# A change to a kernel

A Trainium2 kernel in Tile. Each change is traced through the code before it is run; then its result is given, and at the end why.

## The inputs

From the reference program:

~~~python
D_MODEL = 1024
BATCH = 1
SEQ = 256
DEPTH = 2
ATT_HEADS = 8
ATT_HEAD_DIM = 64
ATT_WIDTH = ATT_HEADS * ATT_HEAD_DIM
IDX_HEADS = 4
IDX_DIM = 64
TOPK_MAX = 256
Q_BLOCK = 128
M_HEADS = 4
M_HEAD_DIM = 128
M_WIDTH = M_HEADS * M_HEAD_DIM
CHUNK = 128
CONV_K = 4
D_FF = 2816
ROPE_THETA = 10000.0
EPS = 1e-6
IN_SIZES = (ATT_WIDTH, ATT_HEAD_DIM, ATT_HEAD_DIM, IDX_HEADS * IDX_DIM, IDX_DIM, IDX_HEADS, 2 * M_WIDTH, M_WIDTH, M_WIDTH, M_HEADS, M_HEADS)
IN_COLS = ATT_WIDTH + 2 * ATT_HEAD_DIM + IDX_HEADS * IDX_DIM + IDX_DIM + IDX_HEADS + 4 * M_WIDTH + 2 * M_HEADS
HEAD_DIM = 64
BLOCK_Q = 128
NEG_INF = -1e30
NORM_EPS = 1e-6
DA_HEADS = 4
DA_QK = DA_HEADS * 2 * HEAD_DIM
DA_V = DA_HEADS * 2 * HEAD_DIM
GRID_W = 64
NA_HEADS = 4
NA_WIDTH = NA_HEADS * HEAD_DIM
NA_WIN_ROWS = 8
NA_WIN_COLS = 16
DIL_CONFIGS = ((128, 1), (512, 4), (2048, 16))
DIL_GROUPS = 3
DIL_HEADS = 4
DIL_WIDTH = DIL_GROUPS * DIL_HEADS * HEAD_DIM
DIL_OUT = DIL_HEADS * HEAD_DIM
def setup_inputs(seed=0):
    out = dict(first_inputs(seed))
    for name, value in second_inputs(seed + 1).items():
        if name != "x":
            out[name + "_2"] = value
    return out
def setup_inputs(seed=0):
    import zlib
    import numpy as np
    out = dict(_drawn_inputs(seed))
    spreads = {}
    factors = {'conv_b': 3.434,
     'q_norm': 4.907,
     'k_norm': 5.29,
     'm_norm': 2.984,
     'ffn2_norm': 2.941,
     'mix_norm_g_2': 8.0,
     'ffn_norm_g_2': 4.126,
     'da_lambda_2': 5.318,
     'da_subln_g_2': 8.0,
     'na_rpb_2': 8.0,
     'router_group_b_2': 8.0,
     'router_expert_b_2': 6.783,
     'final_norm_g_2': 2.836}
    for name, (base, spread) in spreads.items():
        noise = np.random.default_rng([zlib.crc32(name.encode()), seed]).standard_normal(out[name].shape)
        drawn = base * np.exp(spread * noise) if base else spread * noise
        out[name] = jnp.asarray(drawn.astype(out[name].dtype))
    for name, factor in factors.items():
        out[name] = (out[name] * factor).astype(out[name].dtype)
    return out
~~~

## The kernel

This version passes the check below. Parts that the changes do not touch are left out, as marked.

~~~python
# ... lines 1 to 5 stand in the diff
from concourse import mybir
F32 = mybir.dt.float32
F32R = mybir.dt.float32r
AF = mybir.ActivationFunctionType
ALU = mybir.AluOpType
S = 256
D = 1024
KT = 8
DFF = 2816
EPS = 1e-6
RING = 5
SPL = 4
BIG = 7
LA = 2
ADA_STEPS = 2 * KT + 4
# ... lines 21 to 68 left out
    return bass.AP(tensor=t.tensor, offset=t.offset + off, ap=[list(d) for d in dims])
class Ctx:
    pass
def setup(es, tc, aps):
# ... lines 73 to 75 left out
    es.enter_context(tc.manual_schedule())
    c.const = es.enter_context(tc.tile_pool(name="const", bufs=1))
    c.ring = es.enter_context(tc.tile_pool(name="ring", bufs=RING))
# ... lines 79 to 96 stand in the diff
    cv = lambda n: t[:, CO[n][1]:CO[n][1] + CO[n][2]]
    if i == 0:
        c.ident = cv("ident")
# ... lines 100 to 113 left out
def mm(c, out, lhsT, rhs, start, stop):
    c.nc.tensor.matmul(out, lhsT, rhs, start=start, stop=stop, skip_group_check=True)
class WStream:
    def __init__(self, c, items):
        self.c, self.items = c, items
        self.ready, self.loaded, self.pos = [], [], 0
        self.then, self.end = None, len(items)
# ... lines 121 to 132 left out
    def fill(self, n):
        nc = self.c.nc
        while len([r for r in self.ready if type(r) is tuple]) < n and (self.loaded or self.pos < self.end):
            if not self.loaded:
                self.load()
            raw, a, b, step = self.loaded.pop(0)
            if not step:
                self.ready.append(raw)
                continue
            for r in range(0, a, step):
                o, e = r * b, step * b
                pair = self.c.spl.tile([128, 2048], F32R, name="pair")
                hi, lo = pair[:, 0:1024], pair[:, 1024:2048]
                nc.scalar.copy(hi[:, :e], raw[:, o:o + e])
                nc.vector.tensor_sub(lo[:, :e], raw[:, o:o + e], hi[:, :e])
                self.ready.append((hi, lo))
    def get(self):
        self.fill(LA + 1)
        return self.ready.pop(next(i for i, r in enumerate(self.ready) if type(r) is tuple))
    def get_raw(self):
        n = LA + 1
        while all(type(r) is tuple for r in self.ready):
            self.fill(n)
            n += 1
        return self.ready.pop(next(i for i, r in enumerate(self.ready) if type(r) is not tuple))
class Side:
    def __init__(self):
        self.tasks = []
    def add(self, g):
        self.tasks.append(g)
        return g
    def tick(self, n=1):
        for _ in range(n):
# ... lines 166 to 171 left out
        while self.tasks if g is None else g in self.tasks:
            self.tick()
def pipe(units, width=2):
    units, active, free = list(units), [], True
# ... lines 176 to 188 left out
def sum_squares(c, eng, ssum, sqs):
    nc = c.nc
    for b in range(4):
        sq = ssum if b == 0 else sqs[b % len(sqs)]
        nc.scalar.square(sq, c.x[:, 2 * b:2 * b + 2])
# ... lines 194 to 218 stand in the diff
    nc.scalar.copy(r, p[:, :S])
    return rc, r
def ffn_items(wg, wu, wd, extra=()):
# ... lines 222 to 225 left out
    for p in range(np_):
        out += [gu(wg, p), gu(wu, p)]
        if p:
            out.append(dn(p - 1))
    out.append(dn(np_ - 1))
    n, total = ADA_STEPS * (len(extra) // KT), 2 * len(out) - 3
    for r in reversed(range(len(extra))):
        step = (r // KT) * ADA_STEPS + 2 * (r % KT)
# ... lines 234 to 245 stand in the diff
        count = 0
        def tick():
            nonlocal count
            total = 6 * NP - 3
            for _ in range(min(n_extra, n_extra * (count + 1) // total) - min(n_extra, n_extra * count // total)):
                next(extra, None)
            count += 1
# ... lines 253 to 259 stand in the diff
                    for kk in range(4):
                        k = half * 4 + kk
                        for f in range(2):
                            o = t[:, f * 256:(f + 1) * 256]
                            w = slice(kk * 256 + f * 128, kk * 256 + f * 128 + 128)
                            mm(c, o, hi[:, w], c.xh[:, k], k == 0 and f == 0, False)
                            mm(c, o, hi[:, w], c.xl[:, k], False, False)
# ... lines 267 to 273 stand in the diff
            nc.vector.tensor_mul(v(gt), v(gp), rb)
            nc.scalar.activation(gt, gt, AF.Silu)
            ut = pool.tile([128, 512], F32, name="ut", bufs=1)
            nc.vector.tensor_mul(v(ut), v(up), rb)
            nc.vector.tensor_mul(ut, ut, gt)
            hh = pool.tile([128, 512], F32R, name="hh")
            hl = pool.tile([128, 512], F32R, name="hl")
            nc.scalar.copy(hh, ut)
            nc.vector.tensor_sub(hl, ut, hh)
            hs[p] = (hh, hl)
        def down(p):
            hh, hl = hs.pop(p)
            for f in range(2):
                hi, lo = ws.get()
                sl = slice(f * 256, f * 256 + 256)
                for m in range(8):
                    o = acc[m // 2][:, (m % 2) * 256:(m % 2) * 256 + 256]
# ... lines 291 to 314 stand in the diff
P1 = dict(gate_b=(0, 8), qn=(8, 64), qns=(72, 64), kn=(136, 64), kns=(200, 64), m_norm=(264, 512),
          conv_w=(776, 32), conv_b=(808, 8))
P1W = 816
def mixer1_items(w, wif, wout):
    out = []
    rows = lambda h: slice(h * 512, h * 512 + 512)
# ... lines 321 to 331 left out
def proj_tok(c, ws, ncols, tick, done=None):
    ps = [c.bank("wk") for _ in range(2)]
    for j in range(4):
        hi, lo = ws.get()
# ... lines 336 to 348 left out
def proj_feat(c, ws, tick, done=None):
    p = c.bank("wk")
    per, nk, xh, xl = 4, KT, c.xh, c.xl
    for j in range(2):
        hi, lo = ws.get()
        for kk in range(per):
            k = j * per + kk
            for f in range(2):
# ... lines 357 to 360 left out
                mm(c, o, lo[:, w], xh[:, k], False, k == nk - 1)
        if j and done:
            done(p)
        tick()
    return p
def pe_t(c, out, in_):
    n = in_.shape[0]
    c.nc.tensor.transpose(out, in_, c.ident[:n, :n])
# ... lines 369 to 393 stand in the diff
        tI = T([128, 4, S], "tI")
        qT = T([128, 4, S], "qT")
# ... lines 396 to 398 left out
        def index():
            z = tb[:, :, 128:448].rearrange("p t (h d) -> p t h d", d=64)
            ra = T4((2, 5, 64)).rearrange("p (t h d) -> p t h d", t=2, h=5)
# ... lines 402 to 540 left out
        hs = T([128, 2, 4], "hs")
        att = T([128, 4, S], "att")
# ... lines 543 to 619 left out
        at = side.add(attention())
# ... lines 621 to 682 left out
        def mlstm_out(t):
# ... lines 684 to 710 left out
            for h in range(4):
                o = hn[:, t, h * 128:h * 128 + 128]
                nc.scalar.activation(o, nus[h // 2][:, h % 2, 0:128], AF.Copy, scale=den[:, h:h + 1])
                junk = T([128, 128], "e0", 4)
                nc.scalar.activation(junk, nus[h // 2][:, h % 2, 0:128], AF.Square, scale=den[:, h:h + 1],
                                     accum_out=hs[:, t, h:h + 1])
# ... lines 717 to 746 left out
        acc = [pa() for _ in range(4)]
        side.add(pipe([mlstm_out(0), mlstm_out(1)]))
        for h in range(2):
            for n in range(2):
                for j in range(2):
                    hi, lo = ws.get()
                    for kk in range(2):
                        k = h * 4 + j * 2 + kk
                        for m in range(4):
                            o = acc[n * 2 + m // 2][:, (m % 2) * 256:(m % 2) * 256 + 256]
                            w = slice(kk * 512 + m * 128, kk * 512 + m * 128 + 128)
                            mm(c, o, hi[:, w], yh[:, k], k == 0 and m % 2 == 0, False)
                            mm(c, o, hi[:, w], yl[:, k], False, False)
# ... lines 760 to 768 stand in the diff
    return [([(w[k * 128:k * 128 + 128, None, cb * 2048:cb * 2048 + 2048], 0, 1, 0, 2048)], 1, 2048, 0)
            for cb in cbs for k in range(KT)]
def silu_c(c, pool, cc):
    nc = c.nc
    cs = pool.tile([128, 8], F32, name="cs", bufs=1)
    nc.scalar.activation(cs, cc, AF.Tanh, scale=0.5)
# ... lines 775 to 824 left out
    for mp in range(4):
# ... lines 826 to 828 left out
def mixer2_items(w, pa_, pn, pd, wout):
# ... lines 830 to 834 left out
    G = 4608
# ... lines 836 to 838 left out
    dn = lambda mp: ([(rr(wout[mp * 256:mp * 256 + 256, :]), 0, 2, 0, 1024)], 2, 1024, 1)
    gates = lambda mp: [feat(G + (mp * 3 + b) * 256) for b in range(3)]
    out += gates(0) + gates(1)
    for mp in range(4):
        out.append(proj(mp))
        if mp + 2 < 4:
            out += gates(mp + 2)
# ... lines 846 to 882 stand in the diff
            nc.vector.scalar_tensor_tensor(c.xl[:, k - 1], hs.pop(k - 1), shift[:, k - 1:k], c.xh[:, k - 1],
                                           op0=ALU.add, op1=ALU.subtract)
def split(c, hi, lo, src):
    c.nc.scalar.copy(hi, src)
    c.nc.vector.tensor_sub(lo, src, hi)
def mixer2_consts(c, pool, l, par, mod, lam_init):
    nc = c.nc
    T = lambda shape, name: pool.tile(shape, F32, name=f"{name}{l}", bufs=1)
    P = lambda n: par[:, P2[n][0]:P2[n][0] + P2[n][1]]
    G = T([128, 8], "G")
# ... lines 893 to 897 left out
    nc.vector.tensor_reduce(ls, lp, axis=mybir.AxisListType.X, op=ALU.add)
    nc.scalar.activation(ls, ls, AF.Exp)
    lam = T([128, 1], "lam")
    nc.vector.scalar_tensor_tensor(lam, ls[:, 0:1], lam_init, ls[:, 1:2], op0=ALU.add, op1=ALU.subtract)
# ... lines 902 to 908 stand in the diff
    pw = lambda: c.bank("wk")
# ... lines 910 to 916 stand in the diff
        oh[n] = keep.tile([128, k, S], F32R, name="oh" + n)
        ol[n] = keep.tile([128, k, S], F32R, name="ol" + n)
    gts = {}
    def gate_items(mp):
        for b in range(3):
            g = gts[mp, b] = keep.tile([128, 512], F32, name="gate", bufs=6)
            proj_feat(c, ws, tick, lambda p: nc.scalar.activation(g, p, AF.Tanh, scale=0.5))
# ... lines 924 to 930 stand in the diff
                r = T([128, 2, S], "rot", 10)
                u = T([128, 2, S], "nm", 3)
                ps = bass.AP(tensor=p.tensor, offset=p.offset + S, ap=[list(p.ap[0]), [-S, 2], [1, S]])
                nc.vector.scalar_tensor_tensor(r, p, scale, c.cosf[:, None, :].to_broadcast([128, 2, S]),
                                               op0=ALU.mult, op1=ALU.mult)
                nc.vector.scalar_tensor_tensor(u, ps, scale, c.sinf, op0=ALU.mult, op1=ALU.mult)
                nc.vector.tensor_add(r, r, u)
                have[name] = r
            proj_feat(c, ws, tick, done)
        def values(name):
            def done(ps):
                v = T([128, 2, 512], name[0:1] + "v", 1 if name == "av" else 2)
                nc.scalar.copy(v[:, 0], ps[0])
                nc.vector.tensor_copy(v[:, 1], ps[1])
                have[name] = v
            proj_tok(c, ws, 512, tick, done)
        def plain(name, scale):
            def done(p):
                r = T([128, 2, S], "rot", 10)
                nc.scalar.activation(r.rearrange("p a s -> p (a s)"), p, AF.Copy, scale=scale)
                have[name] = r
# ... lines 952 to 956 left out
        def diff(g):
            yield from wait(("q", g), ("k", g))
# ... lines 959 to 976 left out
            for m in range(4):
                e.append(T([128, 2, S], "e", 6))
                for t in range(2):
                    nc.scalar.activation(e[m][:, t], lg[m][:, t * 256:t * 256 + 256], AF.Exp, bias=mx[:, m, t:t + 1],
                                         accum_out=sm[:, m, t:t + 1])
                if m == 1:
                    yield
            yield from wait("av")
# ... lines 985 to 1029 left out
        def dilated(t):
            yield from wait(*[(n, g) for n in "qk" for g in range(2, 5)])
# ... lines 1032 to 1053 left out
            yield from wait("v0", "v1")
# ... lines 1055 to 1084 left out
        def neigh(j):
            yield from wait("qn", "kn")
# ... lines 1087 to 1101 left out
            for i in range(2):
                e.append(T([128, 2, S], "e", 6))
                for t in range(2):
                    nc.vector.tensor_tensor_reduce(e[i][:, t], lg[i][:, t * 256:t * 256 + 256], nab[2 * j + i][:, t], -1.0, 3.0e38,
                                                   ALU.add, ALU.min, mx[:, i, t:t + 1])
                    nc.scalar.activation(e[i][:, t], e[i][:, t], AF.Exp, scale=-1.0, bias=mx[:, i, t:t + 1],
                                         accum_out=sm[:, i, t:t + 1])
# ... lines 1109 to 1133 left out
        at = side.add(pipe([diff(0), diff(1), dilated(0), dilated(1), neigh(0), neigh(1)]))
# ... lines 1135 to 1148 left out
    acc = [pa() for _ in range(4)]
    def merge(mp):
        ps = [px(), px(), pw()]
        ks = [("a", k, 0) for k in range(4)] + [("n", k, 1) for k in range(2)] + [("d", k, 2) for k in range(2)]
        for half in range(2):
            hi, lo = ws.get()
            for kk in range(4):
                n, k, b = ks[half * 4 + kk]
                last = k == (3 if n == "a" else 1)
# ... lines 1158 to 1168 left out
        mh = keep.tile([128, 512], F32R, name="mh", bufs=2)
        ml = keep.tile([128, 512], F32R, name="ml", bufs=2)
        nc.scalar.activation(mh, m[0], AF.Copy, scale=0.5)
        nc.vector.scalar_tensor_tensor(ml, m[0], 0.5, mh, op0=ALU.mult, op1=ALU.subtract)
        return mh, ml
    def down(mp, mh, ml):
        for f in range(2):
            hi, lo = ws.get()
            sl = slice(f * 256, f * 256 + 256)
            for m in range(8):
                o = acc[m // 2][:, (m % 2) * 256:(m % 2) * 256 + 256]
# ... lines 1180 to 1186 stand in the diff
        if mp + 2 < 4:
            gate_items(mp + 2)
# ... lines 1189 to 1198 stand in the diff
    pos = np.arange(S)
    r, cl = pos // 64, pos % 64
    lo = np.clip(cl - 8, 0, 48)
    dr = r[None, :] - r[:, None] + 7
    dc = cl[None, :] - cl[:, None] + 15
    ok = (cl[None, :] >= lo[:, None]) & (cl[None, :] < lo[:, None] + 16)
# ... lines 1205 to 1208 left out
NE = 32
# ... lines 1210 to 1212 left out
class ExpertSlots:
    def __init__(self, c, w1, w3, w2, big):
        self.c = c
        self.w = (w1, w3, w2)
        seq = [("u", 0, i) for i in range(4)]
        for e in range(1, NE):
            seq += [("u", e, i) for i in range(4)] + [("d", e - 1, i) for i in range(2)]
        self.seq = seq + [("d", NE - 1, i) for i in range(2)]
        b = [big] * BIG
        turn = [c.ring] * RING + [c.spl] * SPL + b
        n, rest = divmod(len(self.seq) - BIG, len(turn))
        self.pools = b + turn * n + ([c.spl] * SPL + b)[:rest]
        self.slots = len(turn)
        self.tiles, self.pos, self.used = {}, 0, 0
    def fetch(self, kind, e, i, t):
        nc = self.c.nc
        w1, w3, w2 = self.w
# ... lines 1230 to 1246 left out
    def get(self, kind, e, i):
        t = self.tiles.pop((kind, e, i))
        return t
    def done(self, n=1):
        self.used += n
        self.pump()
def expert_up(c, p, x, slots):
    for k in range(KT):
        v = slots(k // 2).rearrange("p (k a c) -> p k a c", k=2, a=2)
        for h in range(2):
            mm(c, p[64 * h:64 * h + 64, :].rearrange("p (a c) -> p a c", a=2), x[:, k],
               v[:, k % 2, :, 256 * h:256 * h + 256], k == 0, k == KT - 1)
def expert_act(c, pool, p):
    s = pool.tile([128, 256], F32, name="sg", bufs=2)
    c.nc.scalar.activation(s, p[:, 0:256], AF.Silu)
    h = pool.tile([128, 256], F32, name="hm", bufs=2)
# ... lines 1263 to 1276 stand in the diff
            mm(c, p[64 * f:64 * f + 64, :], ht[:, r % 2, 64 * (r // 2):64 * (r // 2) + 64],
               v[:, r % 2, 512 * f:512 * f + 512], r == 0, r == 3)
# ... lines 1279 to 1281 left out
def scatter(c, acc, y, st, first, last):
    for f in range(4):
        for h in range(2):
            k = 4 * h + f
            r = slice(64 * h, 64 * h + 64)
# ... lines 1287 to 1293 stand in the diff
        pe_t(c, p[:, t * 128:t * 128 + 128], w)
    st = pool.tile([128, S], F32, name="st", bufs=3)
    c.nc.scalar.copy(st, p[:, 0:S])
    return st
def affine(c, on_act, out, in_, scale, shift):
    if on_act:
        c.nc.scalar.activation(out, in_, AF.Identity, scale=scale, bias=shift)
    else:
        c.nc.vector.tensor_scalar(out, in_, scale, shift, op0=ALU.mult, op1=ALU.add)
def router_weights(c, pool, par, mod, wr, rcol, G):
# ... lines 1304 to 1328 stand in the diff
    for b in range(2):
        for t in range(2):
            nc.scalar.activation(hh[:, t, b * 512:b * 512 + 512], pt[2 * t + b], AF.Copy, scale=rc[:, t:t + 1])
    def onehot(v, n, name):
        m = T([128, 2], name + "m")
        V.tensor_reduce(m, v, axis=X, op=ALU.max)
        mb = m[:, :, None].to_broadcast([128, 2, n])
        e = T([128, 2, n], name + "e")
        V.tensor_tensor(e, v, mb, op=ALU.is_equal)
        V.scalar_tensor_tensor(e, e, -64.0, c.iota[:, None, 0:n].to_broadcast([128, 2, n]), op0=ALU.mult, op1=ALU.add)
        f = T([128, 2], name + "f")
        V.tensor_reduce(f, e, axis=X, op=ALU.min)
# ... lines 1341 to 1351 left out
    V.tensor_reduce(le, l48.rearrange("p t g e -> p t e g"), axis=X, op=ALU.add)
    o1, m1 = onehot(le, 8, "a")
    V.scalar_tensor_tensor(le, o1, NEG, le, op0=ALU.mult, op1=ALU.add)
    o2, m2 = onehot(le, 8, "b")
    oh = [T([128, 2, 4, 8], "oh0"), T([128, 2, 4, 8], "oh1")]
    for o, e in zip(oh, (o1, o2)):
        V.tensor_mul(o, ogb, e[:, :, None, :].to_broadcast([128, 2, 4, 8]))
# ... lines 1359 to 1365 stand in the diff
    mm(c, p[:, 32:64], one, ohs[:, 0], False, True)
    mm(c, p[:, 64:96], one, ohs[:, 0], True, False)
    mm(c, p[:, 64:96], one, ohs[:, 1], False, True)
    for b in range(2):
        for t in range(2):
            o = slice(b * 512, b * 512 + 512)
            V.scalar_tensor_tensor(hl[:, t, o], pt[2 * t + b], rc[:, t:t + 1], hh[:, t, o], op0=ALU.mult, op1=ALU.subtract)
    pos = T([128, 2, 32], "pos")
# ... lines 1374 to 1377 left out
    mosti = T([128, 1], "mosti", dt=I32)
# ... lines 1379 to 1407 left out
    V.tensor_reduce(pg, eg, axis=X, op=ALU.add)
    w1 = T([128, 2], "w1")
    V.scalar_tensor_tensor(w1, d, 1.0, pg, op0=ALU.add, op1=ALU.mult)
    V.reciprocal(w1, w1)
    w2 = T([128, 2], "w2")
    V.tensor_mul(w2, d, w1)
    wm = T([128, 2, 32], "wm")
# ... lines 1415 to 1417 left out
    acc = [c.bank("acc") for _ in range(4)]
    xe = {0: T([128, KT, 256], "xe", 2)}
    for _ in gather(gt, 256, xe[0]):
# ... lines 1421 to 1423 left out
    for e in range(NE + 2):
        if e < NE:
# ... lines 1426 to 1430 left out
            up = pw()
            expert_up(c, up, xe[e // 4][:, :, (e % 4) * CAP:(e % 4 + 1) * CAP], lambda i: tiles[i])
            es_.done(4)
            if e == NE - 1:
                more()
            hms[e] = expert_act(c, pool, up)
            sts[e] = weighted(c, pool, lambda t: pos[:, t, e:e + 1], lambda t: wm[:, t, e:e + 1])
# ... lines 1438 to 1443 stand in the diff
            dt_ = [es_.get("d", e - 1, i) for i in range(2)]
            ys[e - 1] = expert_down(c, pool, ht, lambda i: dt_[i])
# ... lines 1446 to 1456 stand in the diff
    n = nc.values_load(mosti[0:1, 0:1], min_val=0, max_val=S)
    with tc.If(n > CAP):
        with tc.For_i(0, NE, 1) as e:
            tiles = [big.tile([128, 2048], F32, name="raw") for _ in range(6)]
            for i in range(4):
                v = tiles[i].rearrange("p (k a c) -> p k a c", k=2, a=2)
                for a, w in enumerate((w1, w3)):
                    nc.sync.dma_start(v[:, :, a], w[bass.ds(e, 1), i * 256:i * 256 + 256].rearrange("o (k p) c -> p (o k) c", p=128))
            for i in range(2):
                nc.sync.dma_start(tiles[4 + i].rearrange("p (k c) -> p k c", k=2),
                                  w2[bass.ds(e, 1), i * 256:i * 256 + 256].rearrange("o (k p) c -> p (o k) c", p=128))
# ... lines 1468 to 1474 stand in the diff
                    nc.vector.tensor_scalar(g, c.iota[:, 0:CAP], pr[:, t:t + 1], None, op0=ALU.is_equal)
                    gt.append(g)
                for k in range(KT):
                    o = p[:, k * CAP:(k + 1) * CAP]
                    for t in range(2):
                        mm(c, o, hh[:, t, k * 128:k * 128 + 128], gt[t], k == 0 and t == 0, False)
                        mm(c, o, hl[:, t, k * 128:k * 128 + 128], gt[t], False, t == 1)
# ... lines 1482 to 1497 stand in the diff
                nc.vector.tensor_copy(a[:, :, 0:31], tmp[:, :, 0:31])
PG = dict(ffn1=0, mix=16, ffn2=32, final=48, c=56)
def program(tc, a):
    nc = tc.nc
    with ExitStack() as es:
        c = setup(es, tc, a)
        K = c.const
        fs = es.enter_context(ExitStack())
        pool = fs.enter_context(tc.tile_pool(name="first", bufs=1, side="right", reuse_waits="tile"))
        c.x = pool.tile([128, KT, S], F32, name="x0")
# ... lines 1508 to 1511 left out
        gain = lambda n, l=0: g[:, PG[n] + 8 * l:PG[n] + 8 * l + 8]
        par2 = [K.tile([128, P2W], F32, name=f"par2_{l}") for l in range(2)]
        mod = [K.tile([128, 48], F32, name=f"mod{l}") for l in range(2)]
        items = []
        cbs = [[(0, 0), (0, 1)], [(0, 2)], [(1, 0), (1, 1)], [(1, 2)]]
# ... lines 1517 to 1525 left out
        ws = WStream(c, items)
        ws.end = ends[0]
        par1 = [pool.tile([128, P1W], F32, name="par1", bufs=1)]
        load_consts(c, 1, pool)
        for l in range(2):
            nc.gpsimd.dma_start(par2[l], a["par2"][l])
        cs = silu_c(c, pool, gain("c"))
# ... lines 1533 to 1554 stand in the diff
            with ExitStack() as le:
                st = {}
                def open_slots():
                    big = le.enter_context(tc.tile_pool(name="big", bufs=BIG, side="right", reuse_waits="tile"))
# ... lines 1559 to 1582 stand in the diff
    rows = lambda t: np.broadcast_to(t.reshape(1, -1), (128, t.size))
    cols = lambda t: t.reshape(-1, 128).T
    halves = lambda t: np.concatenate([t[32:], t[:32]])
    o = {}
    o["x"] = c_(v["x"][0].T.reshape(KT, 128, S).transpose(1, 0, 2))
# ... lines 1588 to 1627 left out
~~~

## The check

Each version is built for the chip and then run in the instruction-level simulator with its race detector on. The run must end, and the outputs must be finite and agree with the reference within bounds. A version can fail by a data race, a semaphore race, a deadlock, NaN or inf, wrong values, a read of memory that it has not written, or a refusal by the build. The simulator fills memory that was never written with NaN and refuses most reads of bytes that still belong to an earlier tile. Tile gives a tile its slot at its first write; tiles of one tag take their slots in the order in which the code first writes them, while other ready work may be reordered; a deadlock over slots is found when the kernel is built.

## Change 1, to the kernel above

~~~diff
--- before.py
+++ after.py
@@ -1,5 +1,5 @@
 import math
-from contextlib import ExitStack, contextmanager
+from contextlib import ExitStack
 import numpy as np
 import concourse.bass as bass
 import concourse.tile as tile
@@ -79,18 +79,23 @@
     c.spl = es.enter_context(tc.tile_pool(name="spl", bufs=SPL))
     c.xh = c.const.tile([128, KT, S], F32R, name="xh")
     c.xl = c.const.tile([128, KT, S], F32R, name="xl")
+    ps = es.enter_context(tc.tile_pool(name="ps", bufs=1, space=bass.MemoryType.PSUM, reuse_waits="tile"))
+    c.bank = lambda tag="wk": ps.tile([128, 512], F32, name=tag, bufs=4 if tag == "acc" else 2)
+    turn = iter(())
+    def either():
+        nonlocal turn
+        t = next(turn, None)
+        if t is None:
+            turn = iter(("ax",))
+            t = "wk"
+        return c.bank(t)
+    c.either = either
     load_consts(c, 0, c.const)
     c.ones = c.const.tile([128, 1], F32, name="ones")
     nc.vector.memset(c.ones, 1.0)
     c.nhalf = c.const.tile([128, 32], F32, name="nhalf")
     nc.gpsimd.memset(c.nhalf, -0.5)
     return c
-@contextmanager
-def banks(c, wk=4, acc=4, ax=0):
-    with c.tc.tile_pool(name="ps", bufs=1, space=bass.MemoryType.PSUM, reuse_waits="tile") as pool:
-        n = dict(wk=wk, acc=acc, ax=ax)
-        c.bank = lambda tag="wk": pool.tile([128, 512], F32, name=tag, bufs=n[tag])
-        yield
 def load_consts(c, i, pool):
     t = pool.tile([128, CW[i]], F32, name=f"cst{i}")
     c.nc.gpsimd.dma_start(t, c.a[f"cst{i}"])
@@ -194,25 +199,25 @@
         if b:
             eng.tensor_add(ssum, ssum, sq)
     return ssum
-def prep_norm(c, g, ssum, sqs):
+class Scaled:
+    def __init__(self, c, g):
+        self.c, self.g = c, g
+    def done(self, k):
+        c, g = self.c, self.g[:, k:k + 1]
+        c.nc.scalar.activation(c.xh[:, k], c.x[:, k], AF.Copy, scale=g)
+        c.nc.vector.scalar_tensor_tensor(c.xl[:, k], c.x[:, k], g, c.xh[:, k], op0=ALU.mult, op1=ALU.subtract)
+    def pe(self):
+        pass
+def finish_norm(c, pool, ssum, tags):
     nc = c.nc
-    for k in range(KT):
-        nc.scalar.activation(c.xh[:, k], c.x[:, k], AF.Copy, scale=g[:, k:k + 1])
-        nc.vector.scalar_tensor_tensor(c.xl[:, k], c.x[:, k], g[:, k:k + 1], c.xh[:, k],
-                                       op0=ALU.mult, op1=ALU.subtract)
-    return sum_squares(c, nc.gpsimd, ssum, sqs)
-def finish_norm(c, pool, ssum, row=True):
-    nc = c.nc
-    p = c.bank("wk")
+    p = c.bank(tags[0])
     for t in range(2):
         for i in range(2):
             mm(c, p[:, t:t + 1], ssum[:, i, t * 128:t * 128 + 128], c.ones[:, 0:1], i == 0, i == 1)
     rc = pool.tile([128, 2], F32, name="rc", bufs=1)
     nc.vector.tensor_scalar(rc, p[:, 0:2], 1.0 / D, EPS, op0=ALU.mult, op1=ALU.add)
     nc.gpsimd.tensor_tensor(rc, rc, c.nhalf[:, 0:2], op=ALU.pow)
-    if not row:
-        return rc, None
-    p = c.bank("wk")
+    p = c.bank(tags[1])
     for t in range(2):
         mm(c, p[:, t * 128:t * 128 + 128], rc[:, t:t + 1].to_broadcast([128, 128]), c.ident, True, True)
     r = pool.tile([128, S], F32, name="rstd", bufs=1)
@@ -234,12 +239,12 @@
         piece = -(-(step + 1) * total // n) - 1
         out.insert(piece // 2, extra[r])
     return out
-def ffn(c, ws, g, extra=None, n_extra=0, xo=None):
+def ffn(c, ws, pre, extra=None, n_extra=0, xo=None):
     nc, tc = c.nc, c.tc
     NP = DFF // 256
-    with banks(c, wk=3, ax=1), tc.tile_pool(name="ffn", bufs=2, reuse_waits="tile") as pool:
+    with tc.tile_pool(name="ffn", bufs=2, reuse_waits="tile") as pool:
         c.ada_tmp = (pool.tile([128, 2048], F32, name="adapart", bufs=1), pool.tile([128, 512], F32, name="adarow", bufs=1))
-        ssum = prep_norm(c, g, pool.tile([128, 2, S], F32, name="ssum", bufs=1), [pool.tile([128, 2, S], F32, name="sq") for _ in range(2)])
+        ssum = sum_squares(c, nc.gpsimd, pool.tile([128, 2, S], F32, name="ssum", bufs=1), [pool.tile([128, 2, S], F32, name="sq") for _ in range(2)])
         rstd = None
         acc = [c.bank("acc") for _ in range(4)]
         hs = {}
@@ -253,7 +258,7 @@
         def gu(p):
             nonlocal rstd
             gp = c.bank("wk")
-            up = c.bank("wk")
+            up = c.bank("ax")
             for t in (gp, up):
                 for half in range(2):
                     hi, lo = ws.get()
@@ -267,7 +272,7 @@
                             mm(c, o, lo[:, w], c.xh[:, k], False, k == 7)
                     tick()
             if p == 0:
-                rstd = finish_norm(c, pool, ssum)[1]
+                rstd = finish_norm(c, pool, ssum, ("wk", "ax"))[1]
             rb = rstd[:, None, :].to_broadcast([128, 2, S])
             v = lambda t: t.rearrange("p (f s) -> p f s", f=2)
             gt = pool.tile([128, 512], F32, name="gt", bufs=1)
@@ -291,24 +296,37 @@
                     w = slice(m * 128, m * 128 + 128)
                     mm(c, o, hi[:, w], hh[:, sl], p == 0 and f == 0 and m % 2 == 0, False)
                     mm(c, o, hi[:, w], hl[:, sl], False, False)
-                    mm(c, o, lo[:, w], hh[:, sl], False, p == NP - 1 and f == 1)
+                    mm(c, o, lo[:, w], hh[:, sl], False, False)
                 tick()
+        def last():
+            hh, hl = hs.pop(NP - 1)
+            w2 = [ws.get() for _ in range(2)]
+            for b in range(4):
+                for m in (2 * b, 2 * b + 1):
+                    o = acc[b][:, (m % 2) * 256:(m % 2) * 256 + 256]
+                    w = slice(m * 128, m * 128 + 128)
+                    for f, (hi, lo) in enumerate(w2):
+                        sl = slice(f * 256, f * 256 + 256)
+                        mm(c, o, hi[:, w], hh[:, sl], False, False)
+                        mm(c, o, hi[:, w], hl[:, sl], False, False)
+                        mm(c, o, lo[:, w], hh[:, sl], False, f == 1)
+                pre.pe()
+                for k in (2 * b, 2 * b + 1):
+                    a = acc[b][:, (k % 2) * 256:(k % 2) * 256 + 256]
+                    if xo is None:
+                        nc.vector.scalar_tensor_tensor(c.x[:, k], a, 0.5, c.x[:, k], op0=ALU.mult, op1=ALU.add)
+                    else:
+                        v = lambda t: t.rearrange("p (j c) -> p j c", c=4)
+                        nc.vector.scalar_tensor_tensor(xo[:, k].rearrange("p (c j) -> p j c", c=4), v(a), 0.5, v(x0[:, k]),
+                                                       op0=ALU.mult, op1=ALU.add)
+                    pre.done(k)
+            pre.pe()
         for p in range(NP):
             gu(p)
             if p:
                 down(p - 1)
-        down(NP - 1)
-        for b in range(4):
-            xv = c.x[:, 2 * b:2 * b + 2].rearrange("p k s -> p (k s)")
-            if xo is None:
-                nc.vector.scalar_tensor_tensor(xv, acc[b], 0.5, xv, op0=ALU.mult, op1=ALU.add)
-                continue
-            v = lambda t: t.rearrange("p (k j c) -> p k j c", k=2, c=4)
-            for k in range(2):
-                nc.vector.scalar_tensor_tensor(xo[:, 2 * b + k].rearrange("p (c j) -> p j c", c=4), v(acc[b])[:, k], 0.5,
-                                               v(xv)[:, k], op0=ALU.mult, op1=ALU.add)
-    if xo is not None:
-        c.x = xo
+        x0, c.x = c.x, xo or c.x
+        last()
 NEG = -3.0e38
 GONE = -3.4028e38
 FAR = -1.0e30
@@ -369,25 +387,25 @@
 def swapped(t, dims_before, off=0):
     return bass.AP(tensor=t.tensor, offset=t.offset + off + 32,
                    ap=[list(t.ap[0])] + [list(d) for d in dims_before] + [[-32, 2], [1, 32]])
-def mixer1(c, ws, g, par):
+def mixer1(c, ws, pre, par):
     nc, tc = c.nc, c.tc
     side = Side()
-    pw = lambda: c.bank("wk")
+    pw = c.either
     pa = lambda: c.bank("acc")
-    with banks(c), tc.tile_pool(name="mix1", bufs=1, reuse_waits="tile") as pool:
+    with tc.tile_pool(name="mix1", bufs=1, reuse_waits="tile") as pool:
         T = lambda shape, name, bufs=1, dt=F32: pool.tile(shape, dt, name=name, bufs=bufs)
         def T4(shape, rest=None):
             t = pool.tile([128, 1024], F32, name="s4", bufs=3)
             n = int(np.prod(shape))
             return t[:, :n]
         P = lambda n: par[:, P1[n][0]:P1[n][0] + P1[n][1]]
-        ssum = prep_norm(c, g, T([128, 4, S], "att")[:, 0:2], [T4((2, S)).rearrange("p (a s) -> p a s", a=2) for _ in range(2)])
+        ssum = sum_squares(c, nc.gpsimd, T([128, 4, S], "att")[:, 0:2], [T4((2, S)).rearrange("p (a s) -> p a s", a=2) for _ in range(2)])
         tab = T([128, 2, 2, 2, 64], "tab")
         for i, (a, b) in enumerate((("qn", "qns"), ("kn", "kns"))):
             nc.gpsimd.tensor_mul(tab[:, i, 0], c.cos2, P(a)[:, None, :].to_broadcast([128, 2, 64]))
             nc.gpsimd.tensor_mul(tab[:, i, 1], c.sin2, P(b)[:, None, :].to_broadcast([128, 2, 64]))
         psb = proj_tok(c, ws, 460, side.tick)
-        rc, rstd = finish_norm(c, pool, ssum)
+        rc, rstd = finish_norm(c, pool, ssum, ("ax", "ax"))
         tb = T([128, 2, 460], "tb")
         for t in range(2):
             nc.scalar.activation(tb[:, t], psb[t][:, :460], AF.Copy, scale=rc[:, t:t + 1])
@@ -760,9 +778,10 @@
                             mm(c, o, lo[:, w], yh[:, k], False, k == 7)
                     side.tick(2)
             side.drain()
-        for b in range(4):
-            xv = c.x[:, 2 * b:2 * b + 2].rearrange("p k s -> p (k s)")
-            nc.vector.tensor_add(xv, acc[b], xv)
+        for k in range(KT):
+            nc.vector.tensor_add(c.x[:, k], acc[k // 2][:, (k % 2) * 256:(k % 2) * 256 + 256], c.x[:, k])
+            pre.done(k)
+        pre.pe()
 P2 = dict(mix_g=(0, 8), ffn_g=(8, 8), ada_b=(16, 48), subln=(64, 128), lam=(192, 256), rb=(448, 36), c=(484, 8))
 P2W = 492
 def ada_items(w, cbs):
@@ -846,37 +865,49 @@
         if mp:
             out.append(dn(mp - 1))
     return out + [dn(3)]
-def token_sums(c, pool, junk, extra=None):
-    nc = c.nc
-    pt = [c.bank("acc") for _ in range(4)]
-    ss = pool.tile([128, 2, 3], F32, name="ss", bufs=1)
-    for k in range(KT):
-        for t in range(2):
-            pe_t(c, pt[2 * t + k // 4][:, (k % 4) * 128:(k % 4) * 128 + 128], c.x[:, k, t * 128:t * 128 + 128])
-        if extra:
-            extra(k)
-        if k in (3, 5, 7):
-            n, o = (512, 0) if k == 3 else (256, (k - 5) * 128)
-            for t in range(2):
-                nc.scalar.activation(junk()[:, 0:n], pt[2 * t + k // 4][:, o:o + n], AF.Square,
-                                     accum_out=ss[:, t, (k - 3) // 2:(k - 1) // 2])
-    rc = pool.tile([128, 2], F32, name="rc", bufs=1)
-    nc.vector.tensor_reduce(rc, ss, axis=mybir.AxisListType.X, op=ALU.add)
-    nc.vector.tensor_scalar(rc, rc, 1.0 / D, EPS, op0=ALU.mult, op1=ALU.add)
-    nc.gpsimd.tensor_tensor(rc, rc, c.nhalf[:, 0:2], op=ALU.pow)
-    return rc, pt
+class Sums:
+    def __init__(self, c, pool, extra=None):
+        self.c, self.extra = c, extra
+        self.ss = pool.tile([128, 2, 3], F32, name="ss", bufs=1)
+        self.rc = pool.tile([128, 2], F32, name="rc", bufs=1)
+        self.ready, self.seen, self.pt = [], set(), None
+    def done(self, k):
+        self.ready.append(k)
+    def pe(self):
+        c, nc = self.c, self.c.nc
+        if self.ready and not self.pt:
+            self.pt = [c.bank(n) for n in ("ax", "ax", "wk", "wk")]
+        for k in self.ready:
+            for t in range(2):
+                pe_t(c, self.pt[2 * t + k // 4][:, (k % 4) * 128:(k % 4) * 128 + 128], c.x[:, k, t * 128:t * 128 + 128])
+            if self.extra:
+                self.extra(k)
+            self.seen.add(k)
+            for i, (a, n) in enumerate(((0, 4), (4, 2), (6, 2))):
+                if k in range(a, a + n) and self.seen >= set(range(a, a + n)):
+                    junk = c.xl.rearrange("p k s -> p (k s)")
+                    for t in range(2):
+                        nc.scalar.activation(junk[:, 0:n * 128], self.pt[2 * t + a // 4][:, (a % 4) * 128:(a % 4 + n) * 128],
+                                             AF.Square, accum_out=self.ss[:, t, i:i + 1])
+        self.ready = []
+    def rstd(self):
+        nc, rc = self.c.nc, self.rc
+        nc.vector.tensor_reduce(rc, self.ss, axis=mybir.AxisListType.X, op=ALU.add)
+        nc.vector.tensor_scalar(rc, rc, 1.0 / D, EPS, op0=ALU.mult, op1=ALU.add)
+        nc.gpsimd.tensor_tensor(rc, rc, self.c.nhalf[:, 0:2], op=ALU.pow)
+        return rc
 def token_row(c, rc):
-    p = c.bank("wk")
+    p = c.bank("acc")
     for t in range(2):
         mm(c, p[:, t * 128:t * 128 + 128], rc[:, t:t + 1].to_broadcast([128, 128]), c.ident, True, True)
     return p[:, 0:S]
-def norm_mod(c, pool, tmp, G, shift):
+def norm_mod(c, sums, tmp, G, shift):
     nc = c.nc
-    rrow = token_row(c, token_sums(c, pool, lambda: tmp(512))[0])
+    rrow = token_row(c, sums.rstd())
     hs = {}
     for k in range(KT + 1):
         if k < KT:
-            hs[k] = tmp(S)
+            hs[k] = tmp()
             nc.vector.scalar_tensor_tensor(hs[k], c.x[:, k], G[:, k:k + 1], rrow, op0=ALU.mult, op1=ALU.mult)
             nc.scalar.activation(c.xh[:, k], hs[k], AF.Identity, bias=shift[:, k:k + 1])
         if k:
@@ -902,7 +933,7 @@
     gs = P("subln")
     nc.vector.tensor_scalar(gs, gs, 1.0 - lam_init, None, op0=ALU.mult)
     return G, lam, gs
-def mixer2(c, ws, mod, bias_ap, consts, after_att, prepare):
+def mixer2(c, ws, sums, pre, mod, bias_ap, consts, after_att, prepare):
     nc, tc = c.nc, c.tc
     side = Side()
     tick = side.tick
@@ -910,7 +941,6 @@
     pa = lambda: c.bank("acc")
     px = lambda: c.bank("ax")
     es = ExitStack()
-    es.enter_context(banks(c, wk=2, ax=2))
     keep = es.enter_context(tc.tile_pool(name="m2k", bufs=1, reuse_waits="tile"))
     oh, ol = {}, {}
     for n, k in (("a", 4), ("n", 2), ("d", 2)):
@@ -924,7 +954,7 @@
     with tc.tile_pool(name="m2a", bufs=1, reuse_waits="tile") as pool:
         T = lambda shape, name, bufs=1, dt=F32: pool.tile(shape, dt, name=name, bufs=bufs)
         G, lam, gs = consts
-        norm_mod(c, pool, lambda n: T([128, 512], "e", 6)[:, 0:n], G, mod[:, 0:8])
+        norm_mod(c, sums, lambda: T([128, 512], "e", 6)[:, 0:S], G, mod[:, 0:8])
         def rot(name, scale):
             def done(p):
                 p = p.rearrange("p (a s) -> p a s", a=2)
@@ -1180,7 +1210,24 @@
                 w = slice(m * 128, m * 128 + 128)
                 mm(c, o, hi[:, w], mh[:, sl], mp == 0 and f == 0 and m % 2 == 0, False)
                 mm(c, o, hi[:, w], ml[:, sl], False, False)
-                mm(c, o, lo[:, w], mh[:, sl], False, mp == 3 and f == 1)
+                mm(c, o, lo[:, w], mh[:, sl], False, False)
+    def last(mh, ml):
+        w2 = [ws.get() for _ in range(2)]
+        for b in range(4):
+            for m in (2 * b, 2 * b + 1):
+                o = acc[b][:, (m % 2) * 256:(m % 2) * 256 + 256]
+                w = slice(m * 128, m * 128 + 128)
+                for f, (hi, lo) in enumerate(w2):
+                    sl = slice(f * 256, f * 256 + 256)
+                    mm(c, o, hi[:, w], mh[:, sl], False, False)
+                    mm(c, o, hi[:, w], ml[:, sl], False, False)
+                    mm(c, o, lo[:, w], mh[:, sl], False, f == 1)
+            pre.pe()
+            for k in (2 * b, 2 * b + 1):
+                nc.vector.scalar_tensor_tensor(c.x[:, k], acc[b][:, (k % 2) * 256:(k % 2) * 256 + 256], mod[:, 16 + k:17 + k],
+                                               c.x[:, k], op0=ALU.mult, op1=ALU.add)
+                pre.done(k)
+        pre.pe()
     prev = None
     for mp in range(4):
         cur = merge(mp)
@@ -1189,10 +1236,7 @@
         if mp:
             down(mp - 1, *prev)
         prev = cur
-    down(3, *prev)
-    for m in range(8):
-        nc.vector.scalar_tensor_tensor(c.x[:, m], acc[m // 2][:, (m % 2) * 256:(m % 2) * 256 + 256], mod[:, 16 + m:17 + m],
-                                       c.x[:, m], op0=ALU.mult, op1=ALU.add)
+    last(*prev)
     es.close()
 def na_bias(rpb):
     H = rpb.shape[0]
@@ -1263,14 +1307,14 @@
     c.nc.vector.tensor_mul(h, s, p[:, 256:512])
     return h
 def expert_t(c, pool, h):
-    p = c.bank("wk")
+    p = c.either()
     for b in range(2):
         pe_t(c, p[:, b * 128:b * 128 + 128], h[:, b * 128:b * 128 + 128])
     t = pool.tile([128, 2, 128], F32, name="ht", bufs=2)
     c.nc.scalar.copy(t, p[:, 0:256].rearrange("p (b s) -> p b s", b=2))
     return t
 def expert_down(c, pool, ht, slots):
-    p = c.bank("wk")
+    p = c.either()
     for r in range(4):
         v = slots(r // 2).rearrange("p (k c) -> p k c", k=2)
         for f in range(2):
@@ -1287,7 +1331,7 @@
             mm(c, acc[k // 2][:, (k % 2) * 256:(k % 2) * 256 + 256], y[r, f * 128:f * 128 + 128], st[r, :],
                first and f % 2 == 0, last)
 def weighted(c, pool, posf, wf):
-    p = c.bank("wk")
+    p = c.either()
     for t in range(2):
         w = pool.tile([128, 128], F32, name="gw", bufs=2)
         c.nc.vector.tensor_scalar(w, c.iota, posf(t), wf(t), op0=ALU.is_equal, op1=ALU.mult)
@@ -1304,25 +1348,33 @@
     nc = c.nc
     P = lambda n: par[:, P2[n][0]:P2[n][0] + P2[n][1]]
     nc.vector.scalar_tensor_tensor(G, mod[:, 32:40], 1.0, P("ffn_g"), op0=ALU.add, op1=ALU.mult)
-    p = c.bank("wk")
+    p = c.either()
     for k in range(KT):
         mm(c, p[:, 0:36], mod[:, 24 + k:25 + k].to_broadcast([128, 128]), wr[:, k], k == 0, k == KT - 1)
     nc.vector.tensor_add(rcol, p[:, 0:36], P("rb"))
     nc.vector.tensor_mul(wr, wr, G[:, :, None].to_broadcast([128, KT, 36]))
-def moe(c, pool, es_, mod, wr, rcol, G, more, ahead):
+class Routed(Sums):
+    def __init__(self, c, pool, wr):
+        super().__init__(c, pool, self.route)
+        self.wr, self.logits, self.n = wr, None, 0
+    def route(self, k):
+        c = self.c
+        if self.logits is None:
+            self.logits = c.bank("acc")
+        for t in range(2):
+            mm(c, self.logits[:, t * 36:t * 36 + 36], c.x[:, k, t * 128:t * 128 + 128], self.wr[:, k],
+               self.n == 0 and t == 0, self.n == KT - 1)
+        self.n += 1
+def moe(c, pool, es_, sums, pre, mod, rcol, G, more, ahead, over):
     nc, tc = c.nc, c.tc
-    pw = lambda: c.bank("wk")
+    pw = c.either
     T = lambda shape, name, bufs=1, dt=F32: pool.tile(shape, dt, name=name, bufs=bufs)
     X = mybir.AxisListType.X
     V = nc.vector
     shift = mod[:, 24:32]
     hh = c.xh.rearrange("p k s -> p (k s)").rearrange("p (t d) -> p t d", t=2)
     hl = c.xl.rearrange("p k s -> p (k s)").rearrange("p (t d) -> p t d", t=2)
-    pl = pw()
-    def column(k):
-        for t in range(2):
-            mm(c, pl[:, t * 36:t * 36 + 36], c.x[:, k, t * 128:t * 128 + 128], wr[:, k], k == 0 and t == 0, k == KT - 1)
-    rc, pt = token_sums(c, pool, lambda: T([128, 512], "y", 3), column)
+    rc, pt, pl = sums.rstd(), sums.pt, sums.logits
     L = T([128, 2, 36], "L")
     for t in range(2):
         V.scalar_tensor_tensor(L[:, t], pl[:, t * 36:t * 36 + 36], rc[:, t:t + 1], rcol, op0=ALU.mult, op1=ALU.add)
@@ -1359,7 +1411,7 @@
     ohs = T([128, 2, 32], "ohs")
     f32 = lambda t: t.rearrange("p t g e -> p t (g e)")
     V.tensor_add(ohs, f32(oh[0]), f32(oh[1]))
-    p = pw()
+    p = c.bank("acc")
     one = c.ones.to_broadcast([128, 128])
     mm(c, p[:, 0:32], c.below, ohs[:, 0], True, True)
     mm(c, p[:, 32:64], c.below, ohs[:, 1], True, False)
@@ -1438,6 +1490,8 @@
             next(nxt, None)
         if 1 <= e <= NE:
             ht = expert_t(c, pool, hms.pop(e - 1))
+        if e == NE + 1:
+            over(acc, mosti, pos, wm)
         if e >= 2:
             scatter(c, acc, ys.pop(e - 2), sts.pop(e - 2), e == 2, e == NE + 1)
         if 1 <= e <= NE:
@@ -1446,11 +1500,12 @@
             es_.done(2)
             if e == NE:
                 ahead()
-    for m in range(8):
-        V.scalar_tensor_tensor(c.x[:, m], acc[m // 2][:, (m % 2) * 256:(m % 2) * 256 + 256], mod[:, 40 + m:41 + m],
-                               c.x[:, m], op0=ALU.mult, op1=ALU.add)
-    return mosti, pos, wm
-def overflow(c, pool, big, w1, w3, w2, mosti, pos, wm, mod, G):
+    for k in (0, 4, 1, 5, 2, 6, 3, 7):
+        V.scalar_tensor_tensor(c.x[:, k], acc[k // 2][:, (k % 2) * 256:(k % 2) * 256 + 256], mod[:, 40 + k:41 + k],
+                               c.x[:, k], op0=ALU.mult, op1=ALU.add)
+        pre.done(k)
+    pre.pe()
+def overflow(c, pool, big, w1, w3, w2, acc, mosti, pos, wm, mod, G):
     nc, tc = c.nc, c.tc
     hh = c.xh.rearrange("p k s -> p (k s)").rearrange("p (t d) -> p t d", t=2)
     hl = c.xl.rearrange("p k s -> p (k s)").rearrange("p (t d) -> p t d", t=2)
@@ -1468,7 +1523,7 @@
             for r in range(1, S // CAP):
                 pr = pool.tile([128, 2], F32, name="pr", bufs=2)
                 nc.vector.tensor_scalar(pr, pos[:, :, 0], -float(CAP * r), None, op0=ALU.add)
-                p = c.bank("wk")
+                p = c.either()
                 gt = []
                 for t in range(2):
                     g = pool.tile([128, 4, CAP], F32R, name="Gt", bufs=4)[:, 0]
@@ -1482,16 +1537,12 @@
                 xe = pool.tile([128, KT, 256], F32, name="xe", bufs=2)[:, :, 0:CAP]
                 for k in range(KT):
                     affine(c, k % 2, xe[:, k], p[:, k * CAP:(k + 1) * CAP], G[:, k:k + 1], mod[:, 24 + k:25 + k])
-                up = c.bank("wk")
+                up = c.either()
                 expert_up(c, up, xe, lambda i: tiles[i])
                 ht = expert_t(c, pool, expert_act(c, pool, up))
                 y = expert_down(c, pool, ht, lambda i: tiles[4 + i])
                 st = weighted(c, pool, lambda t: pr[:, t:t + 1], lambda t: wm[:, t, 0:1])
-                acc = [c.bank("acc") for _ in range(4)]
-                scatter(c, acc, y, st, True, True)
-                for m in range(8):
-                    nc.vector.scalar_tensor_tensor(c.x[:, m], acc[m // 2][:, (m % 2) * 256:(m % 2) * 256 + 256],
-                                                   mod[:, 40 + m:41 + m], c.x[:, m], op0=ALU.mult, op1=ALU.add)
+                scatter(c, acc, y, st, False, False)
             for a in (pos, wm):
                 tmp = pool.tile([128, 2, 32], F32, name="shift", bufs=2)
                 nc.vector.tensor_copy(tmp[:, :, 0:31], a[:, :, 1:32])
@@ -1533,22 +1584,27 @@
         def ada_steps(j):
             for l, cb in cbs[j]:
                 yield from ada(c, ws, cs, *c.ada_tmp, [cb], par2[l], mod[l])
+        pre = Scaled(c, gain("ffn1"))
+        for k in range(KT):
+            pre.done(k)
         for l in range(2):
             if l:
                 par1 = [pool.tile([128, P1W], F32, name="par1", bufs=1)]
             nc.gpsimd.dma_start(par1[0], a["par1"][l])
-            ffn(c, ws, gain("ffn1", l), ada_steps(2 * l), ADA_STEPS * len(cbs[2 * l]))
-            mixer1(c, ws, gain("mix", l), par1[0])
+            ffn(c, ws, Scaled(c, gain("mix", l)), ada_steps(2 * l), ADA_STEPS * len(cbs[2 * l]))
+            mixer1(c, ws, Scaled(c, gain("ffn2", l)), par1[0])
+            pre, xo = Scaled(c, gain("ffn1", 1)), None
             if l:
                 second = es.enter_context(tc.tile_pool(name="second", bufs=1, reuse_waits="tile"))
-                x2 = second.tile([128, KT, S], F32, name="x2")
+                xo = second.tile([128, KT, S], F32, name="x2")
                 load_consts(c, 2, second)
                 wr = second.tile([128, 2, KT, 36], F32, name="wr")
                 nc.gpsimd.dma_start(wr, a["w_router"])
                 rg = [second.tile([128, KT], F32, name=f"rg{i}") for i in range(2)]
                 rcol = [second.tile([128, 36], F32, name=f"rcol{i}") for i in range(2)]
                 m2c = [mixer2_consts(c, second, i, par2[i], mod[i], 0.8 - 0.6 * math.exp(-0.3 * i)) for i in range(2)]
-            ffn(c, ws, gain("ffn2", l), ada_steps(2 * l + 1), ADA_STEPS * len(cbs[2 * l + 1]), x2 if l else None)
+                pre = Sums(c, second)
+            ffn(c, ws, pre, ada_steps(2 * l + 1), ADA_STEPS * len(cbs[2 * l + 1]), xo)
         fs.close()
         for l in range(2):
             w1, w3, w2 = (a[n][l] for n in ("expert_w1_2", "expert_w3_2", "expert_w2_2"))
@@ -1559,24 +1615,25 @@
                     st["big"] = big
                     st["ex"] = ExpertSlots(c, w1, w3, w2, big)
                     ws.then = st["ex"].one
-                mixer2(c, ws, mod[l], a["na_bias"][l], m2c[l], open_slots,
+                routed = Routed(c, second, wr[:, l])
+                mixer2(c, ws, pre, routed, mod[l], a["na_bias"][l], m2c[l], open_slots,
                        lambda: router_weights(c, second, par2[l], mod[l], wr[:, l], rcol[l], rg[l]))
                 ws.then = None
                 st["ex"].pump()
-                with banks(c), tc.tile_pool(name="moe", bufs=1, reuse_waits="tile") as pool:
+                with tc.tile_pool(name="moe", bufs=1, reuse_waits="tile") as pool:
                     def more():
                         ws.end = ends[-1]
                         ws.load(RING)
-                    r = moe(c, pool, st["ex"], mod[l], wr[:, l], rcol[l], rg[l], more, lambda: ws.fill(LA + 1))
-                    overflow(c, pool, st["big"], w1, w3, w2, *r, mod[l], rg[l])
-        with banks(c), tc.tile_pool(name="last", bufs=2, reuse_waits="tile") as pool:
-            sq = [pool.tile([128, 2, S], F32, name="sq", bufs=3) for _ in range(3)]
-            rc, rstd = finish_norm(c, pool, sum_squares(c, nc.vector, sq[0], sq[1:]))
+                    pre = Sums(c, second)
+                    moe(c, pool, st["ex"], routed, pre, mod[l], rcol[l], rg[l], more, lambda: ws.fill(LA + 1),
+                        lambda *r: overflow(c, pool, st["big"], w1, w3, w2, *r, mod[l], rg[l]))
+        with tc.tile_pool(name="last", bufs=2, reuse_waits="tile") as pool:
+            rrow = token_row(c, pre.rstd())
             for b in range(4):
                 y = pool.tile([128, 2, S], F32, name="yo")
                 for i in range(2):
                     k = 2 * b + i
-                    nc.vector.scalar_tensor_tensor(y[:, i], c.x[:, k], gain("final")[:, k:k + 1], rstd, op0=ALU.mult, op1=ALU.mult)
+                    nc.vector.scalar_tensor_tensor(y[:, i], c.x[:, k], gain("final")[:, k:k + 1], rrow, op0=ALU.mult, op1=ALU.mult)
                 nc.sync.dma_start(a["out"][:, 2 * b:2 * b + 2], y)
 def lay_out(v):
     c_ = np.ascontiguousarray
~~~

### Trace

1. Hunks in order.
- `setup`: one PSUM pool `ps`, tags `acc` 4, `wk` 2, `ax` 2. `c.either` alternates `wk`, `ax`. `banks` is removed.
- `Scaled` writes `c.xh[:, k]` and `c.xl[:, k]`. `finish_norm` takes bank tags.
- `ffn`: `up` moves to `ax`. `last()` goes bank by bank over `acc`, updates x and calls `pre`.
- `mixer1`: `pw = c.either`, and a per-k end with `pre.done`.
- `Sums`: `ss`, `rc`, four transposed banks, junk in `c.xl`. `token_row` moves to `acc`.
- `mixer2`: `last` with `pre`, tags unchanged.
- Expert helpers use `either`. `Routed` puts logits in an `acc` bank.
- `moe`: `over` runs before the final scatter. `overflow` scatters into the outer `acc`.
- `program`: order of the `pre` objects, `xo`, and the last norm.

2. PSUM space. 4 + 2 + 2 tiles of [128, 512] F32 are 8 banks of 2 KiB, exactly what the Trainium skill's PSUM page gives per partition. No other PSUM pool is printed, and every `with banks(...)` is gone.

3. Who writes `xh`/`xl` before the first `gu`? `pre = Scaled(c, gain("ffn1"))` and eight `done` calls run before the loop. After that `ffn` gets `gain("mix", l)`, `mixer1` gets `gain("ffn2", l)`, and the l=0 second ffn gets `gain("ffn1", 1)`. Each is the gain of the next block. The overwrites come after the matmuls that read `xh`, and Tile tracks that write-after-read.

4. `last()` in ffn. `x0, c.x = c.x, xo or c.x` runs before `last()`, so `x0` is bound when the closure reads it. With `xo` set, k=0 writes `xo[:, 0]` as "p (c j) -> p j c" from `v(a)` and `v(x0[:, 0])`, all 64 by 4 per partition. One input is PSUM, which VectorE allows. `pe()` later transposes `c.x[:, 0]`, which is `xo`, after that write.

5. Do the removed ticks starve `ada`? NP = 11, `total` = 63. Ticks left: 11·4 + 10·2 = 64, against 66 before. The 63rd tick reaches `n_extra * 63 // 63`, so all steps run. The printed `piece` computation uses the same 63, so the item order still fits.

6. Split slots in `last`: `w2` holds two pairs. First get: three ready, one popped. Second get: fill back to three, pop. Held 2 + ready 2 = 4 = `SPL`. Older pairs have all their matmuls already written in the code, so their slots free without needing `last`. In mixer2 the count is no higher.

7. `finish_norm` at p=0. `gp` holds one `wk`, `up` one `ax`; the tags `("wk", "ax")` take the second of each. `up` cannot release before `rstd` exists, so a third live `ax` would be a deadlock. Could `ada` be holding one? By tick 4 with `n_extra` 40, 40·4//63 = 2 steps have run. The body of `ada` is left out. `adapart` as a 2048-wide SBUF partial and 2·KT + 4 steps fit PSUM use only late, but no printed line proves it, so nothing is concluded.

8. `Sums` in ffn2, l=1. b=0: `ready` is empty, so no bank is taken. b=1: two `ax` and two `wk`; `gp` and `up` of p=10 have had their last readers in `gu(10)`. k=0,1 are transposed at b=1, 2,3 at b=2, when group (0, 4) is complete and Square reads columns 0:512. Group (4, 2) reads 0:256 of the second banks, then k=6,7 write 256:512 of those same banks. That is one bank on two engines, which Tile orders. The closing `pe()` handles 6,7 and group (6, 2).

9. Junk in `c.xl`: its last readers in ffn are the `gu(10)` matmuls. In mixer2 `norm_mod` rewrites it before the projections, and the second junk comes in `last`, after them. In `moe` it is `hl`, and `pe()` comes after `over` and the gathers. Nothing reads the junk itself.

10. Shared tags `ss` and `rc` in `second` have one slot each, and three objects use them. The `Routed` tiles are created before mixer2 but first written in its `last` (`ss`) and in `moe` (`rc`). The first `Sums` has its last reads in `norm_mod`, earlier. The next `Sums` is first written at the end of `moe`; `routed.rc` is last read by the `hl` operations before the expert loop. Creation order is therefore harmless, since a slot comes at the first write.

11. `Routed.logits` is a fifth `acc` tile while mixer2 holds four. Its first write is in `pe()` at b=1. `acc[0]` got its last reads in the k=0,1 updates of b=0, so a slot is free without waiting for later code. Start is `n == 0 and t == 0`; per the PSUM page that clears the bank's bits, so t=1 at n=0 overwrites columns 36:72 and later k accumulate. `wr` must already be scaled: `prepare` does not appear in the printed tail of mixer2, so its call lies earlier; the exact line is left out.

12. `moe` routing: `pt` holds all `wk` and `ax`, logits one `acc`; the counting tile is `c.bank("acc")`, a second. The four accumulators follow once those two are read. `either` tiles become possible after the `hl` writes, which read `pt` last.

13. `over(acc, mosti, pos, wm)` against `overflow(..., w2, acc, mosti, pos, wm, mod, G)`: the argument order matches. At e = 33 the final `scatter` uses `sts` and `ys` of expert 31, already in SBUF, so shifting `pos` and `wm` does no harm. The live `st` takes one of three. Expert reads from `big` finished at e = 32. The inner scatter has start False onto bits set since e = 2, so it adds; the final scatter adds and sets stop. The single `mod[:, 40 + k]` scaling afterwards covers both sums.

14. `mixer1` with `either`: the first `proj_tok` takes both `wk`, the side list has no tasks yet, and `finish_norm` uses `ax, ax`. Later side tasks that use `pw` draw from 2 + 2 instead of four shared slots. Could a task wait for `wk` while `proj_tok` holds both? Under `tc.manual_schedule()` its own remaining matmuls, written behind the task's, could not go ahead, so that would be a deadlock. `mlstm_out` uses `nus[0]` and `nus[1]` per t. The allocation lines are left out, so a cycle is possible but not shown.

15. Final norm: `token_row(c, pre.rstd())` takes an `acc` bank, `pre` being the last `moe`'s `Sums`. Each `yo` multiply has one PSUM input, `rrow`, and two SBUF operands.

16. Weighing. No printed line gives a certain fault. The riskiest new access is the logits tile in an `acc` slot, closed by the k=0,1 updates written before `pe()` at b=1. Remaining risk is a slot deadlock in the unprinted parts of mixer1 or `ada`. The forecast is that the version passes.

Verdict before the run: it passes the check (chance of passing: 69 in 100).

### Result

The version deadlocked.

~~~text
DeadlockException: Deadlock detected!
Tile y_17023 (needed by I-16911, BassTileConditionalBlock from kernel.py::1513) is waiting for a slot of tag 'y' (without tag= or offset=, a tile's tag is its name) of pool 'moe' (bufs=3); only 1 of that tag's slots is held (by y_16883), but this control-flow block can't start until as many are free as its body uses.
If the tiles on a line above must be live at the same time, raise bufs= for their tag or give some of them another tag.
  line 1680, in kernel: with tile.TileContext(nc) as tc:
~~~

## Trying a fix

The message's block at kernel.py::1513, whose body needs y_17023, cannot start while y_16883 holds one of tag y's 3 slots in pool moe. The body of `tc.If(n > CAP)` runs `expert_down` once for each r in `range(1, S // CAP)`. Four experts share a 256-wide `xe`, so CAP is 64 and the body uses three y tiles. The change calls `over` at e == NE + 1 before `scatter` pops `ys[31]`, likely y_16883. That tile's last reader is written behind the block, so neither can proceed. `sts[31]` has the same fault: `st` has bufs=3, and `weighted` also runs three times. A repair can finish the last scatter before the block. The y allocation is left out, and one more slot would cost space, so moving the call cures both tags and keeps the shared `acc`.

~~~diff
--- before.py
+++ after.py
@@ -1491,8 +1491,8 @@
         if 1 <= e <= NE:
             ht = expert_t(c, pool, hms.pop(e - 1))
+        if e >= 2:
+            scatter(c, acc, ys.pop(e - 2), sts.pop(e - 2), e == 2, e == NE + 1)
         if e == NE + 1:
             over(acc, mosti, pos, wm)
-        if e >= 2:
-            scatter(c, acc, ys.pop(e - 2), sts.pop(e - 2), e == 2, e == NE + 1)
         if 1 <= e <= NE:
             dt_ = [es_.get("d", e - 1, i) for i in range(2)]
@@ -1543,5 +1543,5 @@
                 y = expert_down(c, pool, ht, lambda i: tiles[4 + i])
                 st = weighted(c, pool, lambda t: pr[:, t:t + 1], lambda t: wm[:, t, 0:1])
-                scatter(c, acc, y, st, False, False)
+                scatter(c, acc, y, st, False, True)
             for a in (pos, wm):
                 tmp = pool.tile([128, 2, 32], F32, name="shift", bufs=2)
~~~

With the last scatter first, no y or st tile is needed after the block, so all three slots of each tag can be free. The four `acc` tiles stay live, but the body allocates none. Overflow now adds after a matmul with stop set; stop does not clear the written bits, start stays False, and each overflow scatter sets stop again. The remaining risk is a rule about reopened sums or a fault that the build had not reached. Chance of passing: 82 in 100.

The patched version passed the check.

The pass confirms that the block can start once the last `scatter` is written before it; the patched version was not run on a chip. It cures the fault and keeps the shared `acc` with its single scaling. It gives up the single closing after the overflow part: the last expert's scatter now closes the sums before the block, and each of the block's scatters adds to closed sums and closes them again. The printed lines do not show whether the check's inputs make `n > CAP` true, so the pass may not test the values that the block computes. No run tested the changed `last` flag alone, so its need is unproven.

## Why change 1 failed

The deciding rule comes from the message: a control-flow block starts only when as many slots of a tag are free or already held by tiles that its body uses as its body uses, counted up to `bufs`. Tiles that the body does not use and whose readers must come after the block therefore count against it. Before the change, `overflow` ran after `moe` had returned, when every `y` and `st` had been scattered, so its body had all the slots of both tags.

On a chip. The build stops while the instructions are being ordered, so no program exists and nothing reaches a chip.

The trace in hindsight. Step 13 went wrong. It noted that `sts` and `ys` of expert 31 were "already in SBUF" and that "The live `st` takes one of three", then turned to `big` and the scatter flags, as if two free slots were enough for the body. It never counted the tiles that the body itself makes. Conditional blocks are scheduled as a discrete unit, which should have raised the question of whether the body's slots must be free together.

Step 16 put the remaining deadlock risk in mixer1 or `ada`. The patched version leaves those parts unchanged and builds, so no such cycle is there. It also named the logits tile as the riskiest new access, although the block moved between live tiles was the riskier change.

Two counts in the trace are off without bearing on the result. Step 10 speaks of three objects on `ss` and `rc`, but `program` makes five: one `Sums` for the last ffn, and one `Routed` and one `Sums` for each of the two layers. Step 6 lets `fill` add one pair at a time, but `fill` splits a whole item, and mixer2's `dn` item gives two pairs at once. The patched version keeps both parts unchanged and builds.

To carry over. When a conditional block is moved to a point where tiles that its body does not use are still to be read by code that must come after it, add the slots those tiles hold to the slots that the block's body uses of each tag, and compare the sum with `bufs`. The body's share is at most `bufs`, since its tiles can take turns in a slot: this body makes three `xe` tiles with `bufs=2` and still builds.
